# A change to a kernel

A Trainium2 kernel in raw Bass. Each change is traced through the code before it is run; then its result is given, and at the end why.

## The inputs

From the reference program:

~~~python
D_MODEL = 1024
BATCH = 1
SEQ = 512
DEPTH = 2
N_MIXERS = 2
EPS = 1e-6
LRU_WIDTH = 1280
LRU_BLOCKS = 10
LRU_BLOCK_W = LRU_WIDTH // LRU_BLOCKS
LRU_CONV = 4
LRU_C = 8.0
N_HEADS = 16
HEAD_DIM = 64
N_KV = 4
GROUP = N_HEADS // N_KV
N_BRANCH = 3
CMP_BLOCK = 32
CMP_STRIDE = 16
CMP_HIDDEN = 256
SEL_BLOCK = 64
N_SELECT = 8
WINDOW = 512
Q_BLOCK = 64
FORCED_BONUS = 1e4
NEG = -1e30
Q_COLS = N_HEADS * HEAD_DIM
KV_COLS = 2 * N_KV * HEAD_DIM
NSA_IN = Q_COLS + N_BRANCH * KV_COLS + N_BRANCH * N_HEADS
D_FF = 3072
FFN_CONV = 3
GRID_W = 64
Q_BLOCK_2 = 128
N_BRANCHES = 4
BRANCH_WIDTH = 256
A_Q_HEADS = 4
A_KV_HEADS = 2
A_HEAD_DIM = 64
ROPE_THETA = 10000.0
SSM_HEADS = 4
SSM_HEAD_DIM = 64
SSM_GROUPS = 2
SSM_STATE = 128
SSM_CONV = 5
SSM_CHUNK = 128
DIFF_HEADS = 4
DIFF_QK_DIM = 32
DIFF_V_DIM = 64
REL_BUCKETS = 32
REL_MAX_DIST = 128
SGU_GROUPS = 4
SGU_GROUP_DIM = 64
SGU_CHUNK = 128
N_EXPERTS = 16
EC_CAPACITY = 2
D_FF_EXPERT = 1024
PLE_DIM = 256
IN_WIDTH = sum(IN_SIZES)
def setup_inputs(seed=0):
    out = dict(first_inputs(seed))
    for name, value in second_inputs(seed + 1).items():
        if name != "x":
            out[name + "_2"] = value
    return out
def setup_inputs(seed=0):
    import zlib
    import numpy as np
    out = dict(_drawn_inputs(seed))
    spreads = {}
    factors = {'nsa_cmp_b1': 4.101,
     'g_qnorm_2': 8.0,
     'g_knorm_2': 8.0,
     'conv_b_2': 2.722,
     'd_skip_2': 4.017,
     'lambda_q2_2': 3.868,
     'lambda_k2_2': 5.006,
     'g_sgu_2': 2.762,
     'b_spatial_2': 2.82,
     'g_ple_2': 4.461}
    for name, (base, spread) in spreads.items():
        noise = np.random.default_rng([zlib.crc32(name.encode()), seed]).standard_normal(out[name].shape)
        drawn = base * np.exp(spread * noise) if base else spread * noise
        out[name] = __import__('jax').numpy.asarray(drawn.astype(out[name].dtype))
    for name, factor in factors.items():
        out[name] = (out[name] * factor).astype(out[name].dtype)
    return out
~~~

## The kernel

This version passes the check below. Parts that the changes do not touch are left out, as marked.

~~~python
from contextlib import ExitStack, contextmanager
import numpy as np
import concourse.bass as bass
from concourse import mybir
F32 = mybir.dt.float32
U32 = mybir.dt.uint32
F32R = mybir.dt.float32r
ALU = mybir.AluOpType
ACT = mybir.ActivationFunctionType
X = mybir.AxisListType.X
P = 128
TOK = 512
TT = TOK // P
D = 1024
KD = D // P
# ... lines 16 to 18 left out
LRU_N = LRU_W // P
# ... lines 20 to 24 left out
HEADS, KV, GROUP, HD = 16, 4, 4, 64
CMP, STRIDE, CMP_HID = 32, 16, 256
N_CMP = (TOK - CMP) // STRIDE + 1
SC_W = 32
LAYERS = 2
# ... lines 30 to 34 left out
EXPERTS = 16
CAP = 2 * TOK // EXPERTS
SLOTS = EXPERTS * CAP
PLE = 256
# ... lines 39 to 45 stand in the diff
        ("lru_g", KD), ("lru_cw", LRU_N * LRU_K), ("lru_cb", LRU_N), ("gb0", LRU_N), ("gb1", LRU_N),
        ("a_param", LRU_N), ("ffn_g", 2 * KD), ("ffn_cw", 2 * FF_N * FF_K), ("ffn_cb", 2 * FF_N),
        ("nsa_g", KD), ("cmp_pos", 2 * CMP), ("cmp_b1", 4), ("mix_g", 2 * KD), ("q_g", 2), ("k_g", 2),
        ("ssm_cw", 2 * 6 * SSM_K), ("ssm_cb", 2 * 6), ("ssm_g", 4), ("diff_g", 2), ("moe_g", 2 * KD),
# ... lines 50 to 61 left out
def const_tables():
    p = np.arange(P)[:, None]
    eye = np.eye(P)
    tables = {
# ... lines 66 to 77 left out
        "fold": p % QUAD == np.arange(EXPERTS)[None, :],
# ... lines 79 to 87 left out
    tables["before"] = np.where(p < q, NEG, 0.0)
# ... lines 89 to 115 left out
class Weights:
    def __init__(self, source, first, slots, width, ring=None):
        self.ring = ring or list(range(first, first + slots))
        self.source, self.slots, self.width = source, len(self.ring), width
        self.units = source.shape[0]
        self.before = []
class Steps:
# ... lines 123 to 133 left out
    def loop(self, start, end, per):
        with self.eng.Fori(start, end) as i:
            before = self.n
            self.trip = (i - start) * per
            yield i
            assert self.n == before + per, (self.n, before, per)
        self.trip = None
        self.n = before + per * (end - start)
def build(nc, io):
# ... lines 143 to 147 left out
    def sbuf(name, shape, dt=F32, parts=False):
        if parts:
            with nc.sbuf_tensor(name + "_r", shape, F32R) as same:
                rounded[name] = same
        return whole.enter_context(nc.sbuf_tensor(name, shape, dt))
    XT = sbuf("XT", [P, KD, TOK])
    HT = sbuf("HT", [P, KD, TOK], parts=True)
    RING = sbuf("RING", [P, 8, SLOT_W], parts=True)
    AR = sbuf("AR", [P, 24 * TOK], parts=True)
    WK = sbuf("WK", [P, 20 * TOK], parts=True)
    PAR = sbuf("PAR", [P, n_par])
    CST = sbuf("CST", [P, n_const])
    SM = sbuf("SM", [P, 512])
    R1 = sbuf("R1", [P, TOK])[:, :]
# ... lines 162 to 164 left out
    def par(name, i=0, n=1):
        at, _ = pcol[name]
        return PAR[:, bass.ds(at + i, n)]
# ... lines 168 to 173 left out
    def wk(chunk, n=1):
        return WK[:, chunk * TOK:(chunk + n) * TOK]
    def arc(chunk):
        return AR[:, bass.ds(chunk * TOK, TOK)]
    def bank(b, a=0, n=TOK):
        return PS[:, b, a:a + n]
    filled = [whole.enter_context(nc.semaphore(f"slot{k}_filled")) for k in range(8)]
    fills = [0] * 8
    moe_filled = [whole.enter_context(nc.semaphore(f"expert_slot{k}_filled")) for k in range(MOE_R)]
# ... lines 183 to 203 left out
    def prefetch(sp, w, upto=None):
        for j in range(len(w.before), w.slots if upto is None else upto):
            k = w.ring[j]
            w.before.append(fills[k])
            sp.dma_start(slot(w, j), w.source[j]).then_inc(filled[k], 16)
            fills[k] += 16 * len(range(j, w.units, w.slots))
    def stream(sp, w, used):
        with sp.Fori(1, w.units // w.slots) as i:
            for j in range(w.slots):
                sp.wait_ge(used, (i - 1) * w.slots + j + 1)
                sp.dma_start(slot(w, j), w.source[bass.ds(i * w.slots + j, 1)].rearrange("a p n -> p (a n)")
                             ).then_inc(filled[w.ring[j]], 16)
    def arrived(pe, w, j, i=0):
        pe.wait_ge(filled[w.ring[j]], w.before[j] + 16 * (i + 1))
    NORM = " squared summed mean deviation inverse normed"
# ... lines 219 to 223 left out
    def norm_pe(pe, s):
# ... lines 225 to 227 left out
        mm.then_inc(s["summed"], 1)
    DEFER = " squared paired summed mean deviation inverse x_high x_high_act x_low w_high w_split"
# ... lines 230 to 232 left out
    def defer_act(act, s, gain, highs, first, second):
        first()
        for k in range(BY_DVE, KD):
            nc.scalar.activation(r(highs[k]), XT[:, k], ACT.Copy, scale=gain(k)).then_inc(s["x_high_act"], 1)
# ... lines 237 to 242 left out
    def token_sums(pe, s, squared, count, squares, b):
# ... lines 244 to 248 left out
        mm.then_inc(s["summed"], 1)
    def spread_tokens(pe, s, b):
# ... lines 251 to 253 left out
        mm.then_inc(s["spread"], 1)
    def token_inverse(dve, s, b, n):
        dve.wait_ge(s["summed"], 1)
# ... lines 257 to 259 left out
        dve.wait_ge(s["spread"], 1)
    def squares_act(squares, gain=None):
        for k in range(KD):
            yield nc.scalar.activation(squares[k], XT[:, k], ACT.Square, scale=gain(k) if gain else 1.0)
# ... lines 264 to 266 left out
    def defer_dve(dve, s, gain, highs, lows, first, second):
        for k in range(BY_DVE):
            nc.vector.tensor_scalar(r(highs[k]), XT[:, k], gain(k), None, ALU.mult).then_inc(s["x_high"], 1)
        first()
        for k in range(KD):
# ... lines 272 to 274 left out
            nc.vector.scalar_tensor_tensor(out=r(lows[k]), in0=XT[:, k], scalar=gain(k),
                                           in1=r(highs[k]).bitcast(F32), op0=ALU.mult, op1=ALU.subtract).then_inc(s["x_low"], 1)
    def defer_sums(dve, s, squares, squared="squared", paired="paired"):
        add = lambda a, b: nc.vector.tensor_tensor(squares[a], squares[a], squares[b], ALU.add).then_inc(s[paired], 1)
# ... lines 279 to 284 left out
    def defer_pe(pe, s, squares):
        pe.wait_ge(s["paired"], 6)
        nc.tensor.matmul(bank(7), cst("ones"), squares[0], start=True, stop=False)
        nc.tensor.matmul(bank(7), cst("ones"), squares[4], start=False, stop=True).then_inc(s["summed"], 1)
    def defer_inverse(dve, s, before, between, mean=None):
        before()
        dve.wait_ge(s["summed"], 1)
# ... lines 292 to 299 left out
    def r(ap):
        return bass.AP(tensor=rounded[ap.tensor.name], offset=ap.offset, ap=ap.ap)
# ... lines 302 to 309 left out
    def split_weights(pool, s, w, high, used, width=None):
        width = w.width if width is None else width
        def trip(i):
            for j in range(w.slots):
                arrived(pool, w, j, i)
                u = i * w.slots + j
                if not isinstance(i, int) or u >= 2:
                    pool.wait_ge(used, u - 1)
# ... lines 318 to 324 left out
        with pool.Fori(1, w.units // w.slots) as i:
            trip(i)
    def weight_high(act, s, w, u, j, trip, high, used, width=None):
        width = w.width if width is None else width
        arrived(act, w, j, trip)
        if not isinstance(u, int) or u >= 2:
            act.wait_ge(used, u - 1)
# ... lines 332 to 368 left out
    def out_stage(w, src, following, rescale=None):
# ... lines 370 to 372 left out
        with stage("used x_first highs lows banked added scaled") as (block, s):
            def every_unit(eng, body):
# ... lines 375 to 380 left out
                with eng.Fori(1, trips - 1) as i:
# ... lines 382 to 386 left out
            def _(sp):
# ... lines 388 to 390 left out
                if trips < 4:
                    for u in range(w.slots, w.units):
                        sp.wait_ge(s["used"], u - w.slots + 1)
# ... lines 394 to 397 left out
            def _(pe):
                tile = lambda m: slice(m * P, (m + 1) * P)
                def unit(i, j, u):
                    final = isinstance(u, int) and u == w.units - 1
                    if isinstance(u, int) and u == 0:
# ... lines 403 to 412 left out
                        mm.then_inc(s["used"], 1)
# ... lines 414 to 419 left out
                    if not final:
                        mm.then_inc(s["used"], 1)
                every_unit(pe, unit)
            @block.scalar
            def _(act):
                def unit(i, j, u):
                    arrived(act, w, j, i)
                    if not isinstance(u, int) or u >= 2:
                        act.wait_ge(s["used"], u - 1)
# ... lines 429 to 433 left out
            def _(dve):
# ... lines 435 to 452 left out
                for m in range(KD):
                    dve.wait_ge(s["banked"], m + 1)
                    nc.vector.tensor_tensor(XT[:, m], XT[:, m], bank(m), ALU.add).then_inc(s["added"], 1)
# ... lines 456 to 480 left out
    with stage("x0 x1 x2 x3 par1 par2 const1 const2 multiplied gates x_copied conv root2 gated dve_step" + NORM
               + SPLIT + " e_ready decays r_i s_a squares y_gelu root padded z_ready") as (block, s):
        @block.sync
        def _(sp):
            xT = io["xT"].rearrange("p (k t) -> p k t", k=KD)
            def x_part(k):
                sp.dma_start(XT[:, 2 * k:2 * k + 2], xT[:, 2 * k:2 * k + 2]).then_inc(s[f"x{k}"], 16)
            def unit(q):
                u, j = order[q], q % lru_in.slots
                width = D if u % 2 else SLOT_W
                if q >= lru_in.slots:
                    before = order[q - lru_in.slots]
                    if before % 2:
                        sp.wait_ge(s["multiplied"], q - lru_in.slots + 1)
                    else:
                        sp.wait_ge(s["gates"], before // 2 + 1)
                sp.dma_start(RING[:, j, 0:width], io["lru_in"][u][:, 0:width]).then_inc(filled[j], 16)
                fills[j] += 16
            lru_in.before = [fills[j] for j in range(lru_in.slots)]
            sp.dma_start(PAR[:, 0:n_par1], io["params"][:, 0:n_par1]).then_inc(s["par1"], 16)
            x_part(0)
            sp.dma_start(CST[:, 0:n_cst1], io["const"][:, 0:n_cst1]).then_inc(s["const1"], 16)
# ... lines 503 to 506 left out
            sp.dma_start(PAR[:, n_par1:], io["params"][:, n_par1:]).then_inc(s["par2"], 16)
            for q in range(2, lru_in.slots):
                unit(q)
            sp.dma_start(CST[:, n_cst1:], io["const"][:, n_cst1:]).then_inc(s["const2"], 16)
# ... lines 511 to 571 left out
        def _(act):
            def w_high(q):
                j = q % lru_in.slots
                act.wait_ge(filled[j], lru_in.before[j] + 16 * (q // lru_in.slots + 1))
# ... lines 576 to 581 left out
            for k in range(KD):
                if k % 2 == 0:
                    act.wait_ge(s[f"x{k // 2}"], 16)
                nc.scalar.activation(wk(k), XT[:, k], ACT.Square).then_inc(s["squared"], 1)
# ... lines 586 to 626 left out
            for p in range(LRU_N // 2):
                final = p + 1 == LRU_N // 2
# ... lines 629 to 651 left out
        def _(dve):
# ... lines 653 to 669 left out
            dve.wait_ge(s["summed"], 1)
# ... lines 671 to 718 left out
            for p in range(LRU_N // 2):
                final = p + 1 == LRU_N // 2
# ... lines 721 to 741 left out
    def ffn(l, following):
# ... lines 743 to 748 left out
        with stage("used a_scaled conv gelu gated dve_step padded" + DEFER) as (block, s):
# ... lines 750 to 754 left out
            def _(pe):
                def pair(i, j, peeled=False):
                    n = i * 2 + j
                    pe.wait_ge(s["w_split"], 2 * n + 1)
                    if not peeled:
                        pe.wait_ge(s["a_scaled"], n - 1)
                    in_unit(w, 2 * j, j, WH, list(zip(XH, XL))).then_inc(s["used"], 1)
                    pe.wait_ge(s["w_split"], 2 * n + 2)
                    if not peeled:
                        pe.wait_ge(s["gated"], n - 1)
                    in_unit(w, 2 * j + 1, 2 + j, WH, list(zip(XH, XL))).then_inc(s["used"], 1)
                for mm in first_units(pe, s, WH, [slot(w, u) for u in range(2)], (0, 2), XH, XL):
                    mm.then_inc(s["used"], 1)
# ... lines 768 to 797 left out
            def _(dve):
# ... lines 799 to 807 left out
                def unit(i, j, ahead=True):
                    n = i * 2 + j
                    cw = lambda k: par("ffn_cw", (l * FF_N + n) * FF_K + k)
                    dve.wait_ge(s["used"], 2 * n + 1)
# ... lines 812 to 822 left out
                    dve.wait_ge(s["used"], 2 * n + 2)
# ... lines 824 to 851 left out
    def att_pe(pe, s, items, first, then=lambda n: None, before=lambda n: None):
# ... lines 853 to 908 left out
    def att_act(act, s, items, first, then=lambda n: None):
# ... lines 910 to 925 left out
        def copy(n):
# ... lines 927 to 929 left out
            elif n >= 2:
                act.wait_ge(s["summed_v"], min(n - 1, first))
# ... lines 932 to 968 left out
    def block_part(v, n):
# ... lines 970 to 973 left out
        first = at + v * CMP + a * STRIDE
# ... lines 975 to 987 left out
    with stage("in_proj free v_feat v_turned g_w g_high g_low g_in g_feat g_turned w2 v_out gates gates_seen k_blocks" + DEFER) as (block, s):
# ... lines 989 to 991 left out
        def _(sp):
            prefetch(sp, nsa_v)
            sp.dma_start(WG, io["nsa_gate"]).then_inc(s["g_w"], 16)
            sp.dma_start(W2, io["nsa_w2"]).then_inc(s["w2"], 16)
# ... lines 996 to 1094 left out
    with stage("used blocks hidden turned act_in padded k_in v_in k_out v_out hot rows rows_out rows_stored gain") as (block, s):
        @block.sync
        def _(sp):
            prefetch(sp, nsa_w1)
            sp.dma_start(HOT, io["hot"]).then_inc(s["hot"], 16)
# ... lines 1100 to 1105 left out
        def _(dve):
# ... lines 1107 to 1110 left out
            dve.wait_ge(s["used"], 4)
# ... lines 1112 to 1123 left out
        def _(pe):
            for v in range(2):
                if v:
                    pe.wait_ge(s["blocks"], 16)
                for u in range(4):
# ... lines 1129 to 1134 left out
                    mm.then_inc(s["used"], 1)
# ... lines 1136 to 1159 left out
        def _(act):
            act.wait_ge(s["padded"], 1)
            for v in range(2):
                act.wait_ge(s["used"], 4 * (v + 1))
# ... lines 1164 to 1178 left out
    with stage("scored maxed exped weighed turned copied summed_v o_copied dve_step spread") as (block, s):
# ... lines 1180 to 1186 left out
        def _(sp):
            sp.dma_start(spread_dram, everywhere).then_inc(s["spread"], 16)
            sp.wait_ge(s["spread"], 16)
        @block.tensor
        def _(pe):
            def score(n):
                c, compressed, t, br = place(n)
                pair = c // GROUP
# ... lines 1195 to 1219 left out
            def values(n):
                c, compressed, t, br = place(n)
                pair = c // GROUP
# ... lines 1223 to 1287 left out
        def _(dve):
# ... lines 1289 to 1307 left out
            def weigh(n):
                c, compressed, t, br = place(n)
                dve.wait_ge(s["exped"], counted(n))
                if compressed:
                    first = 2 * GROUP * (c // GROUP) + c % GROUP
# ... lines 1313 to 1341 left out
        return sp.dma_start(SUM_ROWS[h], bass.AP(tensor=sums_dram.tensor, offset=h * TOK, ap=[[0, P], [12 * TOK, 2], [1, TOK]]))
# ... lines 1343 to 1354 left out
    def mix_project(l):
# ... lines 1356 to 1379 left out
        with stage(sems + DEFER) as (block, s):
            @block.sync
            def _(sp):
                sp.dma_start(WDT, io["mix_dt"][l]).then_inc(s["dt_w"], 16)
                sp.dma_start(WS, io["spatial"][l]).then_inc(s["ws"], 16)
                sp.dma_start(BSP, io["spatial_b"][l]).then_inc(s["bs"], 16)
# ... lines 1386 to 1400 left out
            def _(pe):
# ... lines 1402 to 1421 left out
                def turn_x(c):
                    pe.wait_ge(s["silu"], c + 1)
# ... lines 1424 to 1519 left out
            def _(act):
# ... lines 1521 to 1525 left out
                def silu(i):
                    act.wait_ge(s["conv"], i + 1)
                    nc.scalar.activation(ar(SX + i), ar(SX + i), ACT.Silu, bias=par("ssm_cb", l * 6 + i)).then_inc(s["silu"], 1)
# ... lines 1529 to 1798 left out
    def ssm_scan(l):
# ... lines 1800 to 1804 left out
        with stage("rows2 rows3 masked g_in exped spread weighted y_in dve_step gated squared summed mean root inverse normed x_normed") as (block, s):
# ... lines 1806 to 1856 left out
            def _(dve):
                v = nc.vector
                step = Steps(dve, s["dve_step"])
                def mask(h):
                    if h >= 2:
                        dve.wait_ge(s[f"rows{h}"], 16)
                    for d, name in enumerate(("after", "before")):
# ... lines 1864 to 1871 left out
                def x_normed(k):
                    gain = par("mix_g", l * KD + k) if l else G12[:, k:k + 1]
                    v.scalar_tensor_tensor(out=HT[:, k], in0=XT[:, k], scalar=gain, in1=wk(9),
# ... lines 1875 to 1895 left out
    def attention(l):
        RH = SM[:, 312:312 + 4 * TT]
        lam_init = 0.8 - 0.6 * float(np.exp(-0.3 * l))
        with stage("bias o_out o_done g_inverse g_spread eps_sums" + ATT + HEAD_NORM) as (block, s):
            items = grouped_items()
            FIRST = len(items)
# ... lines 1902 to 1923 left out
            def _(pe):
# ... lines 1925 to 1930 left out
                def bank_free(n):
                    if n in (FIRST, FIRST + 8):
                        pe.wait_ge(s["o_out"], 1 + (n - FIRST) // 8)
                def between(n):
                    if n == FIRST + 1:
                        pe.wait_ge(s["g_inverse"], 1)
                        spread_heads(bank(7), SUMS[0], 0).then_inc(s["g_spread"], 1)
                    if n == FIRST + 5:
                        pe.wait_ge(s["o_done"], 1)
                        spread_heads(bank(7), SUMS[0], 1).then_inc(s["g_spread"], 1)
                    if n == FIRST + 10:
                        pe.wait_ge(s["o_done"], 2)
                        head_sums(0)
                att_pe(pe, s, items, FIRST, between, bank_free)
# ... lines 1945 to 1949 left out
            def _(act):
                def square(c):
                    act.wait_ge(s["summed_v"], FIRST + 8 * (c + 1))
# ... lines 1953 to 1957 left out
                def between(n):
                    if n in (TT + 1, 2 * TT + 1):
                        output(n // TT - 1)
                    if n == FIRST + 9:
                        square(0)
                att_act(act, s, items, FIRST, between)
# ... lines 1964 to 1967 left out
            def _(dve):
                v = nc.vector
                step = Steps(dve, s["dve_step"])
                def between(n):
# ... lines 1972 to 1978 stand in the diff
                        v.tensor_tensor(wk(BR + c), wk(BR + c), bank(7), ALU.mult).then_inc(s["o_done"], 1)
                att_dve(dve, s, step, items, between)
                v.scalar_tensor_tensor(out=SUMS[1], in0=SUMS[1], scalar=EPS, in1=SUMS[1], op0=ALU.mult,
                                       op1=ALU.mult).then_inc(s["eps_sums"], 1)
# ... lines 1983 to 1991 left out
    def merge(l):
# ... lines 1993 to 1997 left out
        with stage("gates_in gates free dve_step" + SPLIT) as (block, s):
# ... lines 1999 to 2003 left out
            def _(pe):
                with pe.Fori(0, KD) as i:
# ... lines 2006 to 2014 left out
            def _(act):
# ... lines 2016 to 2027 left out
                with act.Fori(0, KD - 1) as i:
# ... lines 2029 to 2033 left out
            def _(dve):
# ... lines 2035 to 2051 left out
                        step(v.tensor_tensor(PR[0] if j < NB - 1 else arc(i), PR[0], PR[j], ALU.add))
                with step.loop(0, KD - 1, 3) as i:
                    for j in range(NB):
                        unit(i, j)
# ... lines 2056 to 2068 stand in the diff
    PLACES = SM[:, 344:344 + TT * EXPERTS].rearrange("p (t e) -> p t e", t=TT)
# ... lines 2070 to 2077 stand in the diff
        return nc.vector.tensor_tensor(out, cst("place").unsqueeze(1).unsqueeze(1).to_broadcast([P, TT, 2, CAP]), places,
                                       ALU.is_equal)
    def route(l, pw):
        AF = AFID[:, :, 1:EXPERTS + 1]
# ... lines 2082 to 2084 left out
        AT, PL = (wk(17 + n)[0:EXPERTS] for n in range(2))
        quad = lambda k: slice(QUAD * (k % 4), QUAD * (k % 4 + 1))
        VALS = wk(19)[0:EXPERTS, 0:CAP]
        logits = lambda: bank(1, 0, TT * EXPERTS).rearrange("p (t e) -> p t e", t=TT)
        with stage("scaled squared logits_in logits_out logits_t sums_in sums_out summed mean root act_exp aff_ready aff_t tok_t tok_out "
# ... lines 2090 to 2099 stand in the diff
                for k in range(KD):
                    pe.wait_ge(s["scaled"], k + 1)
                    mm = nc.tensor.matmul(bank(0)[quad(k)], WR[:, k * QUAD:(k + 1) * QUAD], HT[:, k],
                                          start=(k < 4), stop=(k >= 4))
# ... lines 2104 to 2109 left out
                for t in range(TT):
                    mm = nc.tensor.matmul(bank(1, t * EXPERTS, EXPERTS), LT[:, t * P:(t + 1) * P], cst("fold"),
# ... lines 2112 to 2116 left out
                mm.then_inc(s["summed"], 1)
                pe.wait_ge(s["aff_ready"], 1)
                for t in range(TT):
                    mm = nc.tensor.transpose(bank(0, t * P, P)[0:EXPERTS], AF[:, t], cst("ident"))
# ... lines 2121 to 2130 left out
                for t in range(TT):
                    mm = nc.tensor.transpose(bank(6, t * EXPERTS, EXPERTS), PL[:, t * P:(t + 1) * P],
                                             cst("ident")[0:EXPERTS, 0:EXPERTS])
                mm.then_inc(s["places_t"], 1)
            @block.scalar
            def _(act):
                for k in range(KD):
                    nc.scalar.activation(SQ[k], XT[:, k], ACT.Square).then_inc(s["squared"], 1)
# ... lines 2139 to 2145 left out
                for t in range(TT):
                    nc.scalar.activation(AF[:, t], bank(1, t * EXPERTS, EXPERTS), ACT.Exp, bias=MXR[:, t:t + 1],
# ... lines 2148 to 2153 left out
            def _(dve):
                v = nc.vector
                step = Steps(dve, s["dve_step"])
                for k in range(KD):
                    v.tensor_scalar(HT[:, k], XT[:, k], par("moe_g", l * KD + k), None, ALU.mult).then_inc(s["scaled"], 1)
                dve.wait_ge(s["sums_in"], 1)
                v.tensor_copy(LS, bank(7)).then_inc(s["sums_out"], 1)
                dve.wait_ge(s["summed"], 1)
# ... lines 2162 to 2169 left out
                v.tensor_tensor(AF, AF, SU.unsqueeze(2).to_broadcast([P, TT, EXPERTS]), ALU.mult).then_inc(s["aff_ready"], 1)
                step(v.tensor_copy(AFID[:, :, 0:1], cst("tok_p").unsqueeze(2)))
                dve.wait_ge(s["aff_t"], 1)
                step(v.tensor_copy(AT, bank(0)[0:EXPERTS]))
# ... lines 2174 to 2178 left out
                step(v.tensor_tensor_scan(PL, cst("ones")[0:EXPERTS, 0:1].to_broadcast([EXPERTS, TOK]), AT, 0.0, ALU.mult, ALU.add))
                v.tensor_tensor(PL, PL, AT, ALU.mult).then_inc(s["picked"], 1)
                dve.wait_ge(s["places_t"], 1)
                step(v.tensor_copy(PLACES, bank(6, 0, TT * EXPERTS).rearrange("p (t e) -> p t e", t=TT)))
# ... lines 2183 to 2190 stand in the diff
        YH, YL = HT[:, 6:8], HT[:, 2:4]
# ... lines 2192 to 2210 stand in the diff
                def token_step(i, parity, k):
                    if k == 0:
                        pe.wait_ge(s["hots"], i)
                    for t in range(TT):
                        mm = nc.tensor.matmul(bank(k // 4, (k % 4) * P, P), HN[:, t, k * P:(k + 1) * P],
                                              HOTS[parity][:, t], start=(t == 0), stop=(t == TT - 1))
                    if k == KD - 1:
                        mm.then_inc(s["x_in"], 1)
                def first_tokens(k):
                    for t in range(TT):
                        mm = nc.tensor.matmul(bank(4 + k % 4, k // 4 * P, P), HN[:, t, k * P:(k + 1) * P],
# ... lines 2222 to 2230 stand in the diff
                                                  w[:, e * D + half * TOK:e * D + (half + 1) * TOK],
# ... lines 2232 to 2240 stand in the diff
                        for e in range(2):
                            mm = nc.tensor.matmul(bank(4 + half)[e * CAP:(e + 1) * CAP], HI[:, k, e * CAP:(e + 1) * CAP],
                                                  w[:, (2 * row + e) * TOK:(2 * row + e + 1) * TOK],
                                                  start=(k == 0), stop=(k == KD - 1))
                    mm.then_inc(s["used"], 1)
                def back_step(i, k, final=False):
                    if k == 0:
# ... lines 2248 to 2256 stand in the diff
                def select(parity):
                    for t in range(TT):
                        mm = nc.tensor.matmul(bank(7, 0, EXPERTS + 1), HOTS[parity][:, t], AFID[:, t],
                                              start=(t == 0), stop=(t == TT - 1))
                    mm.then_inc(s["sel_in"], 1)
                def pair(i, parity, first=False, final=False):
                    if first:
                        first_tokens(0)
                        first_tokens(1)
                    else:
                        pe.wait_ge(s["x_out"], i)
                    for k in range(KD):
                        if first:
                            pe.wait_ge(s["first_out"], k + 1)
# ... lines 2271 to 2291 stand in the diff
                        pe.wait_ge(s["hidden"], i * 2 + k // 4 + 1)
                        mm = nc.tensor.transpose(bank(6 + k // 4, (k % 4) * P, P), HID[:, k // 4, (k % 4) * P:(k % 4 + 1) * P],
# ... lines 2294 to 2299 stand in the diff
                        down_step(i, n)
                        if n == 1:
                            select(parity)
# ... lines 2303 to 2313 stand in the diff
            def _(act):
                def taken(i, parity):
                    act.wait_ge(s["x_in"], i)
                    nc.scalar.activation(XE_FLAT[parity], PS[:, 0:2].rearrange("p b n -> p (b n)"),
                                         ACT.Copy).then_inc(s["x_out"], 1)
                def pair(i, parity, final=False):
                    act.wait_ge(s["used"], i * UN + KD)
                    nc.scalar.activation(SG, PS[:, 0:2], ACT.Silu).then_inc(s["silu"], 1)
                    act.wait_ge(s["turned"], i + 1)
                    nc.scalar.activation(wk(16, 2), PS[:, 6:8].rearrange("p b n -> p (b n)"), ACT.Copy).then_inc(s["h_out"], 1)
                    if not final:
                        taken(i + 1, 1 - parity)
                    act.wait_ge(s["sel_out"], i * 3 + 3)
                    for half in range(2):
                        act.wait_ge(s["used"], i * UN + (2 * KD + 4 + 4 * half))
                        nc.scalar.activation(r(YH[:, half]), bank(4 + half), ACT.Copy, scale=VALUE).then_inc(s["y_high"], 1)
# ... lines 2330 to 2332 left out
                pair(0, 0)
                with act.Fori(0, PAIRS // 2 - 1) as i2:
                    pair(i2 * 2 + 1, 1)
                    pair(i2 * 2 + 2, 0)
                pair(PAIRS - 1, 1, final=True)
            @block.vector
            def _(dve):
                v = nc.vector
                def y_low(i, halves=(0, 1)):
                    for half in halves:
# ... lines 2343 to 2352 stand in the diff
                    if not final:
                        if not first:
                            dve.wait_ge(s["sel_in"], i)
                        hot_places(i + 1, 1 - parity).then_inc(s["hots"], 1)
                    if not first:
                        add_back(i - 1)
                    dve.wait_ge(s["silu"], i + 1)
                    dve.wait_ge(s["used"], i * UN + 2 * KD)
                    for half in range(2):
                        v.tensor_tensor(HID[:, half], SG[:, half], bank(2 + half), ALU.mult).then_inc(s["hidden"], 1)
                    dve.wait_ge(s["sel_in"], i + 1)
                    chosen = bank(7, 0, EXPERTS + 1)
                    v.tensor_copy(ID, chosen[:, 0:1]).then_inc(s["sel_out"], 1)
                    for e in range(2):
                        rows = slice(e * CAP, (e + 1) * CAP)
                        v.tensor_copy(VALUE[rows], chosen[rows, bass.ds(i * 2 + (1 + e), 1)]).then_inc(s["sel_out"], 1)
                    dve.wait_ge(s["sel_out"], i * 3 + 3)
                    v.tensor_scalar(r(CM), cst("tok"), ID, None, ALU.is_equal).then_inc(s["combs"], 1)
                pair(0, 0, first=True)
                with dve.Fori(0, PAIRS // 2 - 1) as i2:
                    pair(i2 * 2 + 1, 1)
# ... lines 2374 to 2380 stand in the diff
        w = ple_w[l]
        SG, PR, PE_ = [wk(10 + j) for j in range(4)], [wk(14 + j) for j in range(4)], wk(18, 2)
        WH = [AR[:, b * SLOT_W:(b + 1) * SLOT_W] for b in range(2)]
# ... lines 2384 to 2386 left out
        with stage("p_in p_high p_low gates_in scaled_in gates free products added last_squared last_paired" + DEFER) as (block, s):
            @block.sync
            def _(sp):
                sp.dma_start(PE_, io["pT"][l]).then_inc(s["p_in"], 16)
# ... lines 2391 to 2410 left out
            def _(act):
# ... lines 2412 to 2421 left out
                for n in range(KD):
# ... lines 2423 to 2426 left out
                    if n and l == LAYERS - 1:
                        act.wait_ge(s["added"], n)
                        nc.scalar.activation(SQ[n - 1], XT[:, n - 1], ACT.Square).then_inc(s["last_squared"], 1)
            @block.vector
            def _(dve):
# ... lines 2432 to 2439 left out
                for n in range(KD):
# ... lines 2441 to 2447 left out
                    v.tensor_tensor(XT[:, n], XT[:, n], PR[n % 4], ALU.add).then_inc(s["added"], 1)
# ... lines 2449 to 2453 left out
    for l in range(LAYERS):
# ... lines 2455 to 2458 left out
        out_stage(mix_out[l], arc, load_router(l), None if l else (lambda k: nc.vector.scalar_tensor_tensor(
            out=XT[:, k], in0=XT[:, k], scalar=par("final1_g", k), in1=R1, op0=ALU.mult, op1=ALU.mult)))
# ... lines 2461 to 2464 left out
    with stage("squared summed mean root inverse spread normed stored") as (block, s):
# ... lines 2466 to 2470 left out
        def _(act):
            nc.scalar.activation(LAST[2], XT[:, KD - 1], ACT.Square).then_inc(s["squared"], 1)
# ... lines 2473 to 2475 left out
        def _(dve):
            token_inverse(dve, s, 0, D)
            for k in range(KD):
                nc.vector.scalar_tensor_tensor(out=HT[:, k], in0=XT[:, k], scalar=par("final_g", k), in1=bank(1),
                                               op0=ALU.mult, op1=ALU.mult).then_inc(s["normed"], 1)
        @block.sync
        def _(sp):
            for k in range(KD):
                sp.wait_ge(s["normed"], k + 1)
                sp.dma_start(io["out"][:, k * TOK:(k + 1) * TOK], HT[:, k]).then_inc(s["stored"], 16)
# ... lines 2486 to 2495 left out
def lay_out(a):
# ... lines 2497 to 2564 left out
    out["router"] = np.stack([rows_on(np.pad(a["w_router_2"][l], ((0, 0), (0, QUAD - EXPERTS)))) for l in two])
# ... lines 2566 to 2568 left out
    moe = np.empty((LAYERS, EXPERTS // 2, 3, KD, P, 2, D), np.float32)
    for at, name in enumerate(("w_exp_gate_2", "w_exp_up_2")):
        moe[:, :, at] = a[name].reshape(LAYERS, EXPERTS // 2, 2, KD, P, D).transpose(0, 1, 3, 4, 2, 5)
    down = np.stack([a["w_exp_down_2"][:, e::2].reshape(LAYERS, EXPERTS // 2, KD // 2, 2, P, 2, TOK) for e in range(2)], 6)
    moe[:, :, 2] = down.transpose(0, 1, 5, 2, 4, 3, 6, 7).reshape(LAYERS, EXPERTS // 2, KD, P, 2, D)
    out["moe"] = moe.reshape(LAYERS, EXPERTS // 2 * 3 * KD, P, MOE_W)
# ... lines 2575 to 2602 left out
def kernel(**inputs):
# ... lines 2604 to 2607 left out
    io = {name: nc.dram_tensor(name, a.shape, mybir.dt.from_np(a.dtype), kind="ExternalInput").ap()
          for name, a in arrays.items()}
    io["out"] = nc.dram_tensor("out", (P, KD * TOK), F32, kind="ExternalOutput").ap()
    build(nc, io)
    got = run_bass_kernel_spmd(nc, [arrays], core_ids=[0]).results[0]["out"]
    return np.ascontiguousarray(got.reshape(P, KD, TOK).transpose(2, 1, 0).reshape(1, TOK, D))
~~~

## The check

Each version is built for the chip and then run in the instruction-level simulator with its race detector on. The run must end, and the outputs must be finite and agree with the reference within bounds. A version can fail by a data race, a semaphore race, a deadlock, NaN or inf, wrong values, a read of memory that it has not written, or a refusal by the build. The simulator fills memory that was never written with NaN and refuses most reads of bytes that still belong to an earlier tile.

## Change 1, to the kernel above

~~~diff
--- before.py
+++ after.py
@@ -39,7 +39,7 @@
 QUAD = 32
 SLOT_W = 10 * P
 MOE_W = 2 * D
-MOE_R = 12
+MOE_R = 15
 SPAN = TOK + 3 * P
 def param_columns():
     widths = [
@@ -1972,7 +1972,7 @@
                     if n == FIRST - 1:
                         dve.wait_ge(s["exped"], 2 * FIRST)
                         v.reciprocal(SUMS[0], SUMS[0]).then_inc(s["g_inverse"], 1)
-                    if n in (FIRST + 3, FIRST + 7):
+                    if n in (FIRST + 4, FIRST + 8):
                         c = (n - FIRST) // 4
                         dve.wait_ge(s["g_spread"], c + 1)
                         dve.wait_ge(s["o_out"], c + 1)
@@ -2056,13 +2056,21 @@
                 for j in range(NB):
                     unit(KD - 1, j, j < 2)
     RING_FLAT = RING.rearrange("p a n -> p (a n)")
-    def moe_slot(q):
-        j = q % MOE_R
+    def moe_slot(u):
+        j = u % MOE_R
+        if j < 3:
+            return EXTRA[:, j * MOE_W:(j + 1) * MOE_W]
         if j < 5:
-            return RING_FLAT[:, j * MOE_W:(j + 1) * MOE_W]
+            return RING_FLAT[:, (j - 3) * MOE_W:(j - 2) * MOE_W]
         if j < 11:
             return ar(4 * (j - 5), 4)
-        return wk(4, 4)
+        if j == 11:
+            return wk(4, 4)
+        return RING_FLAT[:, (j - 10) * MOE_W:(j - 9) * MOE_W]
+    def moe_load(sp, l, u):
+        sp.dma_start(moe_slot(u), io["moe"][l, u]).then_inc(moe_filled[u % MOE_R], 16)
+    def moe_arrived(pe, l, u):
+        pe.wait_ge(moe_filled[u % MOE_R], 16 * (l * len(range(u % MOE_R, ALL, MOE_R)) + u // MOE_R + 1))
     HOTS = [wk(b).rearrange("p (t c) -> p t c", t=TT) for b in range(2)]
     HN = wk(8, 8).rearrange("p (t c) -> p t c", t=TT)
     SV = SM[:, 0:16].rearrange("p (a c) -> p a c", a=2)
@@ -2070,8 +2078,16 @@
     AFID = SM[:, 256:256 + TT * (EXPERTS + 1)].rearrange("p (t e) -> p t e", t=TT)
     router_in = whole.enter_context(nc.semaphore("router_in"))
     WR = sbuf("WR", [P, KD * QUAD])
+    EARLY = 3
+    EXTRA = sbuf("EXTRA", [P, EARLY * MOE_W])
+    UN = 3 * KD
+    ALL = EXPERTS // 2 * UN
     def load_router(l):
-        return lambda sp: sp.dma_start(WR[:, :], io["router"][l]).then_inc(router_in, 16)
+        def load(sp):
+            sp.dma_start(WR[:, :], io["router"][l]).then_inc(router_in, 16)
+            for u in range(EARLY):
+                moe_load(sp, l, u)
+        return load
     def hot_places(i, parity):
         out = HOTS[parity].rearrange("p t (e c) -> p t e c", e=2)
         places = PLACES[:, :, bass.ds(i * 2, 2)].unsqueeze(3).to_broadcast([P, TT, 2, CAP])
@@ -2090,10 +2106,11 @@
                    "picked places_t hots dve_step") as (block, s):
             @block.sync
             def _(sp):
-                for j in range(MOE_R):
-                    if j == MOE_R - 1:
-                        sp.wait_ge(s["summed"], 1)
-                    sp.dma_start(moe_slot(j), io["moe"][l, j]).then_inc(moe_filled[j], 16)
+                for u in range(EARLY, MOE_R):
+                    if u != 11:
+                        moe_load(sp, l, u)
+                sp.wait_ge(s["summed"], 1)
+                moe_load(sp, l, 11)
             @block.tensor
             def _(pe):
                 pe.wait_ge(router_in, 16 * (l + 1))
@@ -2183,8 +2200,6 @@
                 hot_places(0, 0).then_inc(s["hots"], 1)
     def experts(l):
         PAIRS = EXPERTS // 2
-        UN = 3 * KD
-        before = 16 * UN // MOE_R * PAIRS * l
         XE_FLAT = [HT[:, 0:2].rearrange("p a t -> p (a t)"), wk(2, 2)]
         XE = [x.rearrange("p (k c) -> p k c", k=KD) for x in XE_FLAT]
         HID = SG = HT[:, 4:6]
@@ -2192,19 +2207,17 @@
         HI = wk(16, 2).rearrange("p (k c) -> p k c", k=KD)
         CM = wk(18)
         ID, VALUE = SM[:, 0:1], SM[:, 1:2]
+        def back_bank(k, final):
+            if final:
+                return k - 4 if k >= 4 else 6 + k % 2
+            return (6, 7, 2, 3, 2, 3, 6, 7)[k]
         with stage("used first_in first_out x_in x_out silu hidden turned h_out y_high y_low combs back added hots sel_in sel_out") as (block, s):
             @block.sync
             def _(sp):
-                def load(n, q):
-                    sp.wait_ge(s["used"], n - MOE_R + 1)
-                    sp.dma_start(moe_slot(q), io["moe"][l, bass.ds(n, 1)].rearrange("a p n -> p (a n)")
-                                 ).then_inc(moe_filled[q % MOE_R], 16)
-                with sp.Fori(0, PAIRS - 1) as i:
-                    for q in range(UN):
-                        load(i * UN + (q + MOE_R), q)
-                for q in range(UN - MOE_R):
-                    load((PAIRS - 1) * UN + q + MOE_R, q)
-                sp.wait_ge(s["used"], PAIRS * UN - MOE_R + 5)
+                for u in range(MOE_R, ALL):
+                    sp.wait_ge(s["used"], u - MOE_R + 1)
+                    moe_load(sp, l, u)
+                sp.wait_ge(s["used"], ALL - MOE_R + 3)
                 prefetch(sp, ple_w[l])
             @block.tensor
             def _(pe):
@@ -2222,9 +2235,9 @@
                                               HOTS[0][:, t], start=(t == 0), stop=(t == TT - 1))
                     mm.then_inc(s["first_in"], 1)
                 def matrix_step(i, first, b, rows, k):
-                    q = first + k
-                    pe.wait_ge(moe_filled[q % MOE_R], before + i * (16 * UN // MOE_R) + 16 * (q // MOE_R + 1))
-                    w = moe_slot(q)
+                    u = i * UN + first + k
+                    moe_arrived(pe, l, u)
+                    w = moe_slot(u)
                     for half in range(2):
                         for e in range(2):
                             mm = nc.tensor.matmul(bank(b + half)[e * CAP:(e + 1) * CAP], rows[:, k, e * CAP:(e + 1) * CAP],
@@ -2232,9 +2245,9 @@
                                                   start=(k == 0), stop=(k == KD - 1))
                     mm.then_inc(s["used"], 1)
                 def down_step(i, n):
-                    q = 2 * KD + n
-                    pe.wait_ge(moe_filled[q % MOE_R], before + i * (16 * UN // MOE_R) + 16 * (q // MOE_R + 1))
-                    w = moe_slot(q)
+                    u = i * UN + 2 * KD + n
+                    moe_arrived(pe, l, u)
+                    w = moe_slot(u)
                     half = n // 4
                     for row in range(2):
                         k = 2 * (n % 4) + row
@@ -2248,9 +2261,11 @@
                         pe.wait_ge(s["combs"], i + 1)
                     if k % 4 == 0:
                         pe.wait_ge(s["y_low"], i * 2 + (k // 4 + 1))
-                    b = k - 4 if final and k >= 4 else 6 + k % 2
-                    if k >= 2 and b >= 6:
+                    b = back_bank(k, final)
+                    if final and k in (2, 3):
                         pe.wait_ge(s["added"], i * KD + (k - 1))
+                    if not final and k == 4:
+                        pe.wait_ge(s["added"], i * KD + 4)
                     at = slice((k % 4) * P, (k % 4 + 1) * P)
                     nc.tensor.matmul(bank(b), r(YH[:, k // 4, at]), r(CM), start=True, stop=False)
                     nc.tensor.matmul(bank(b), r(YL[:, k // 4, at]), r(CM), start=False, stop=True).then_inc(s["back"], 1)
@@ -2271,21 +2286,20 @@
                         matrix_step(i, 0, 0, XE[parity], k)
                         if first and k + 2 < KD:
                             first_tokens(k + 2)
-                        if not first and k % 2 and k > 1:
-                            back_step(i - 1, k - 3)
-                            back_step(i - 1, k - 2)
+                        if not first and k in (3, 6):
+                            for n in range(4):
+                                back_step(i - 1, k // 6 * 4 + n)
+                    if not first:
+                        pe.wait_ge(s["added"], i * KD - 2)
                     for k in range(KD):
                         matrix_step(i, KD, 2, XE[parity], k)
-                        if not first and k == 1:
-                            back_step(i - 1, KD - 2)
-                            back_step(i - 1, KD - 1)
-                        if not final and k >= 2 and k < 7:
-                            if k == 2:
-                                pe.wait_ge(s["silu"], i + 1)
-                            token_step(i + 1, 1 - parity, k - 2)
+                        if not final and k == 3:
+                            pe.wait_ge(s["silu"], i + 1)
+                            for n in range(4):
+                                token_step(i + 1, 1 - parity, n)
                     if not final:
+                        token_step(i + 1, 1 - parity, 4)
                         token_step(i + 1, 1 - parity, 5)
-                        token_step(i + 1, 1 - parity, 6)
                     if not first:
                         pe.wait_ge(s["added"], i * KD)
                     for k in range(KD):
@@ -2294,6 +2308,7 @@
                                                  cst("ident"))
                     mm.then_inc(s["turned"], 1)
                     if not final:
+                        token_step(i + 1, 1 - parity, 6)
                         token_step(i + 1, 1 - parity, 7)
                     pe.wait_ge(s["h_out"], i + 1)
                     for n in range(KD):
@@ -2303,11 +2318,8 @@
                         if final and n in (5, 7):
                             back_step(i, n - 5, True)
                             back_step(i, n - 4, True)
-                pair(0, 0, first=True)
-                with pe.Fori(0, PAIRS // 2 - 1) as i2:
-                    pair(i2 * 2 + 1, 1)
-                    pair(i2 * 2 + 2, 0)
-                pair(PAIRS - 1, 1, final=True)
+                for i in range(PAIRS):
+                    pair(i, i % 2, first=(i == 0), final=(i == PAIRS - 1))
                 for k in range(4, KD):
                     back_step(PAIRS - 1, k, True)
             @block.scalar
@@ -2343,10 +2355,10 @@
                         dve.wait_ge(s["y_high"], i * 2 + (half + 1))
                         v.scalar_tensor_tensor(r(YL[:, half]), bank(4 + half), VALUE, r(YH[:, half]).bitcast(F32), ALU.mult,
                                                ALU.subtract).then_inc(s["y_low"], 1)
-                def add_back(i, ks=range(KD), spread=False):
+                def add_back(i, ks=range(KD), final=False):
                     for k in ks:
                         dve.wait_ge(s["back"], i * KD + (k + 1))
-                        v.tensor_tensor(XT[:, k], XT[:, k], bank(k - 4 if spread else 6 + k % 2), ALU.add).then_inc(s["added"], 1)
+                        v.tensor_tensor(XT[:, k], XT[:, k], bank(back_bank(k, final)), ALU.add).then_inc(s["added"], 1)
                 def pair(i, parity, first=False, final=False):
                     if not first:
                         y_low(i - 1)
@@ -2374,7 +2386,7 @@
                     pair(i2 * 2 + 2, 0)
                 pair(PAIRS - 1, 1, final=True)
                 y_low(PAIRS - 1, (0,))
-                add_back(PAIRS - 1, range(4))
+                add_back(PAIRS - 1, range(4), True)
                 y_low(PAIRS - 1, (1,))
                 add_back(PAIRS - 1, range(4, KD), True)
     def embed(l, following):
~~~

### Trace

1. Hunks in order.
 - `MOE_R` 12 to 15: three more `moe_filled` semaphores, the modulus of slots and waits.
 - attention, DVE `between`: the condition becomes `n in (FIRST + 4, FIRST + 8)`; it touches `c`, `g_spread`, `o_out`, `o_done`, bank 7, `wk(BR + c)`.
 - `moe_slot`, `moe_load`, `moe_arrived`: a new slot map over EXTRA, RING, AR, WK, and a new wait count.
 - `EARLY`, `EXTRA`, `UN`, `ALL`; `load_router` also loads units 0..2.
 - `route` sync: units 3..14, with 11 last.
 - `experts`: `back_bank`; sync unrolled; wait `ALL - MOE_R + 3` before `prefetch(sp, ple_w[l])`.
 - `matrix_step`, `down_step`: absolute unit index.
 - `back_step`: bank map and `added` waits.
 - PE `pair`: back steps grouped at k=3 and 6, token steps regrouped, loop unrolled in Python.
 - DVE `add_back`: bank from `back_bank`; the last `range(4)` call passes True.

2. `MOE_R` and the counts. ALL = 8·24 = 192 = 12·15 + 12, so slots 0..11 get 13 loads per layer and slots 12..14 get 12. `moe_arrived` uses `l * len(range(u % MOE_R, ALL, MOE_R)) + u // MOE_R + 1`. For l=0, u=0 this is 16; for l=0, u=191 (slot 11) it is 16·13 = 208; for l=1, u=14 it is 16·(12+1) = 208. These match one +16 per load.

3. Attention hunk, DVE side. The lines are `c = (n - FIRST) // 4`, `dve.wait_ge(s["g_spread"], c + 1)`, `dve.wait_ge(s["o_out"], c + 1)`, then `v.tensor_tensor(wk(BR + c), ..., bank(7), ALU.mult).then_inc(s["o_done"], 1)`. Before the change, n = FIRST+3 gives c = 0 and n = FIRST+7 gives c = 1. After it, n = FIRST+4 gives c = 1 and n = FIRST+8 gives c = 2. The formula for `c` is unchanged context, so the index has moved with the condition.

4. Can `g_spread` reach 2 at the first of these? PE increments it at `if n == FIRST + 1:` (after `g_inverse`), making 1. The second increment is under `if n == FIRST + 5:`, behind `pe.wait_ge(s["o_done"], 1)`. `o_done` is incremented by the DVE multiply of step 3, the only place printed. That multiply now stands behind `g_spread` >= 2.
 So DVE waits for the second `g_spread`, PE waits for the first `o_done`, and neither can be reached. The stage has its own semaphores, listed in `with stage("bias o_out o_done g_inverse g_spread ...")`, so no earlier count helps.

5. Could an omitted line break the cycle? The body of `att_dve` is left out, so whether it calls `between` at FIRST+4 is not visible. If it did not, `o_done` would stay 0 and PE would still stop at FIRST+5. If it calls only the FIRST+8 branch, the wait is for 3 with just two printed increments. Each reading ends with PE held at `o_done` >= 1. The earlier c = 0 path, waiting for 1, is what allowed progress, and it no longer exists. This is a hang on every schedule.

6. Remaining places, slot map. RING_FLAT has 8·1280 = 10240 words, five slots of 2048. j=3,4 map to flat slots 0,1 and j=12..14 to flat slots 2..4, so no two coincide. EXTRA holds three, AR 5..10 as before, `wk(4, 4)` is j=11 and still loads after `summed`. EXTRA is written only by `moe_load`, and each unit's reader waits for `moe_arrived`.

7. Space grows by 24 KiB per partition for EXTRA. XT, HT, RING, AR and WK are 16+16+40+48+40 = 160 KiB; SM, R1, WR and EXTRA add 29. The widths of PAR and CST are partly left out, so the total cannot be formed.

8. Does the `ple_w` prefetch meet live weights? It waits for `used` >= 180, so units 0..179 are done. Units 183 and 184 (j=3,4) still occupy RING_FLAT words 0..4095, which is RING slots 0..2 and most of 3. The ring of `ple_w` is left out: with slots 4..7 only it is safe, with lower slots it is an overwrite. The old wait of 185 covered the whole ring and decides nothing. This stays a possible fault.

9. Back steps, middle pair i=3, serving pair 2. At k=3, `back_step(2, 0..3)` writes banks 6, 7, 2, 3 after `combs` >= 3, which DVE raises after its reads of banks 2, 3 and 7 in pair 2. Bank 6 was copied out before `h_out` 3, which PE has already awaited. At k=6, step 4 waits for `added` >= 2·8+4 = 20, so all four banks have been read. The up matrix waits for `added` >= 3·8−2 = 22, covering steps 4 and 5 on banks 2, 3; the transposes wait for 24, covering 6 and 7. DVE reads the same `back_bank`. Ordered.

10. Token steps, same pair. `token_step(4, 0, 0)` waits for `hots` >= 4 and follows `silu` >= 4, so banks 0, 1 have been read. Step 7 raises `x_in` before PE waits for `h_out`; ACT raises `h_out` before it waits in `taken`, so there is no cycle here.

11. Last pair, i=7. `back_step(7, 2, True)` waits for `added` >= 57 and reuses bank 6; step 3 waits for 58 and reuses bank 7. k >= 4 goes to banks 0..3, and DVE's `add_back` calls pass True, so both sides agree.

12. Weighing. The `ple_w` prefetch is only a possible race and comes later, in `experts`. The attention cycle of steps 4 and 5 is met first, in the earlier stage, and holds on every schedule: DVE asks for the second `g_spread` before giving the `o_done` that the second one needs. The forecast is a deadlock.

Verdict before the run: it deadlocks (chance of passing: 3 in 100).

### Result

The version deadlocked.

~~~text
DeadlockException: Deadlock detected!
simulate(): machine quiescent with 9 timeline(s) still parked — deadlock:
  Core 0: DVE waits for PE, PE waits for DVE.
  The program has branches, so an instruction said to be still to come may never run.
  Core 0: DVE is stuck at I-10509 (EventSemaphore, just before kernel.py:1979): st13_g_spread (Sem216) is 1 and must be >= 2. PE I-10109 (Matmult, kernel.py:1789) would add 1, but comes 29 instructions after I-10075, where PE is stuck.
  Core 0: PE is stuck at I-10075 (EventSemaphore, just before kernel.py:871): st13_weighed (Sem236) is 5 and must be >= 6. DVE I-10520 (TensorScalarPtr, kernel.py:1915) would add 1, but comes 9 instructions after I-10509, where DVE is stuck; 10 more instructions would add to it.
  Core 0: ACT is stuck at I-10347 (Activation, kernel.py:923): st13_maxed (Sem238) is 20 and must be >= 22. DVE I-21355 (ISA, kernel.py:954) would add 1, but comes 4 instructions after I-10509, where DVE is stuck; 19 more instructions would add to it.
  Core 0: SP is stuck at I-10644 (EventSemaphore, just before kernel.py:208): barrier_Pool_Activation_PE_DVE_SP_release (Sem97) is 0 and must be >= 1. PL I-10647 (EventSemaphore, just before kernel.py:197) would add 4, but comes 1 instruction after I-10646, where PL is stuck; 14 more instructions would add to it.
  ... the rest is left out
~~~

## Trying a fix

Steps 3 to 5 found this cycle. The message's DVE wait is `g_spread` 1 against 2; PE, 29 instructions short of the next increment, already stops at `weighed` 5 against 6, before the `o_done` wait that step 4 names. Restoring the condition corrects `c` at both calls.

~~~diff
--- before.py
+++ after.py
@@ -1973,5 +1973,5 @@
                         dve.wait_ge(s["exped"], 2 * FIRST)
                         v.reciprocal(SUMS[0], SUMS[0]).then_inc(s["g_inverse"], 1)
-                    if n in (FIRST + 4, FIRST + 8):
+                    if n in (FIRST + 3, FIRST + 7):
                         c = (n - FIRST) // 4
                         dve.wait_ge(s["g_spread"], c + 1)
~~~

At FIRST + 3 and FIRST + 7, `c` is again 0 and 1, so the waits are for 1 and 2 and the first `o_done` precedes PE's wait at FIRST + 5. No count or space grows. The expert stage now runs for the first time: the `ple_w` prefetch at `used` 180 is safe only if its ring avoids units 183 and 184. The layout, with units 177 to 179 in the upper ring, makes that likely. Chance of passing: 88 in 100.

The patched version passed the check.

The pass confirms the restored condition: the waits ask for 1 and 2 again. It cures the fault and gives up a small part of the change, the move of the two multiplies to FIRST + 4 and FIRST + 8. The forecast guessed at the left-out ring of `ple_w`; the check reported no fault in that prefetch, but no run tested that hunk alone, and the patched version was not run on a chip.

## Why change 1 failed

A wait must not need an increment that its own engine's later instructions have to enable: the rule comes from the code and the message. Before the change, the first trip at which the branch fired gave index 0, so DVE waited for PE's first `g_spread`, which rests on `g_inverse`, an earlier increment of DVE. After it, DVE waits there for the second `g_spread`, and PE cannot come to that before `weighed` reaches 6, which DVE raises only after this wait. The Trainium skill's page on debugging hangs lists unsatisfiable semaphore waits, so a chip would hang too (not run).

The trace in hindsight. The forecast of a deadlock was right, and steps 3 and 4 decided it: `c` is 1 at FIRST + 4 and the wait asks for 2.

Step 5 is false in "Each reading ends with PE held at `o_done` >= 1": PE was stuck earlier, at `weighed`. Step 4's "PE waits for the first `o_done`" is false of this run for the same reason, though its DVE half is right. Step 8 is false in "most of 3": words 0..4095 take RING slots 0..2 and only 256 of the 1280 words of slot 3.

Step 5 left open whether the left-out body of `att_dve` calls `between` at FIRST + 4. The required value 2 in the message settles that it does.

The prefetch doubt in step 8 rests on the left-out ring of `ple_w`. The patched version keeps those lines, and its check reported nothing there; the failing run never reached them.

To carry over. When a change shifts the trip numbers at which a branch fires, recompute every index derived from the trip number inside it, and check that each wait it forms is met by increments that do not depend on later work of the waiting engine.
